# A change to a kernel

A Trainium2 kernel in raw Bass. Each change is traced through the code before it is run; then its result is given, and at the end why.

## The inputs

From the reference program:

~~~python
D_MODEL = 1024
BATCH = 1
SEQ = 512
DEPTH = 1
MLA_HEADS = 8
MLA_NOPE = 64
MLA_ROPE = 32
MLA_QK = MLA_NOPE + MLA_ROPE
MLA_V = 64
Q_LORA = 256
KV_LORA = 128
ROPE_THETA = 10000.0
Q_BLOCK = 128
RWKV_HEADS = 8
RWKV_HEAD = 64
RWKV_WIDTH = RWKV_HEADS * RWKV_HEAD
DECAY_LORA = 64
AAA_LORA = 64
GATE_LORA = 128
RWKV_SLAB = 3 * RWKV_WIDTH + DECAY_LORA + AAA_LORA + GATE_LORA
GN_EPS = 64e-5
IN_SIZES = (Q_LORA, KV_LORA, MLA_ROPE, RWKV_SLAB, D_MODEL, D_MODEL)
D_IN = sum(IN_SIZES)
N_EXPERTS = 32
TOP_K = 4
D_FF = D_MODEL
SWIGLU_LIMIT = 7.0
SWIGLU_ALPHA = 1.702
EXPERT_BLOCK = 128
NORM_EPS = 1e-6
kernel_name = 'hybrid_mla_rwkv7_moe_adaln'
~~~

The reference program's inputs, by name, type and shape:

~~~text
x: float32 [1, 512, 1024]
c: float32 [1, 1024]
positions: int32 [1, 512]
ada_w: float32 [1, 1024, 6144]
ada_b: float32 [1, 6144]
norm_mix_w: float32 [1, 1024]
norm_ffn_w: float32 [1, 1024]
w_in: float32 [1, 1024, 4256]
q_a_norm_w: float32 [1, 256]
w_q_up: float32 [1, 256, 768]
kv_a_norm_w: float32 [1, 128]
w_kv_up: float32 [1, 128, 1024]
q_norm_w: float32 [1, 96]
k_norm_w: float32 [1, 96]
w_o_mla: float32 [1, 512, 1024]
rwkv_mu: float32 [1, 1792]
rwkv_w0: float32 [1, 512]
rwkv_w2: float32 [1, 64, 512]
rwkv_a0: float32 [1, 512]
rwkv_a2: float32 [1, 64, 512]
rwkv_g2: float32 [1, 128, 512]
rwkv_k_k: float32 [1, 512]
rwkv_k_a: float32 [1, 512]
rwkv_r_k: float32 [1, 8, 64]
rwkv_ln_w: float32 [1, 512]
rwkv_ln_b: float32 [1, 512]
rwkv_w_o: float32 [1, 512, 1024]
w_out: float32 [1, 1024, 1024]
w_router: float32 [1, 1024, 32]
b_router: float32 [1, 32]
w_gate_up: float32 [1, 32, 1024, 2048]
b_gate_up: float32 [1, 32, 2048]
w_down: float32 [1, 32, 1024, 1024]
b_down: float32 [1, 32, 1024]
~~~

## The kernel

This version passes the check below. Parts that the changes do not touch are left out, as marked.

~~~python
import math
from contextlib import ExitStack
import concourse.bass as bass
from concourse import mybir
F32 = mybir.dt.float32
F32R = mybir.dt.float32r
BF16 = mybir.dt.bfloat16
I32 = mybir.dt.int32
U32 = mybir.dt.uint32
ALU = mybir.AluOpType
ACT = mybir.ActivationFunctionType
AX_X = mybir.AxisListType.X
P = 128
SEQ, D = 512, 1024
SBUF_END = 229344
NT, KD = SEQ // P, D // P
HEADS, NOPE, ROPE, DV = 8, 64, 32, 64
QK = NOPE + ROPE
HALF = ROPE // 2
Q_LORA, KV_LORA = 256, 128
WIDTH = 512
FT = WIDTH // P
# ... lines 23 to 28 left out
N_EXP, TOP_K, D_FF = 32, 4, 1024
# ... lines 30 to 33 left out
TURN_PARTS = (6.28125, 0.0019340515136718750, 6.283185307179586 - 6.28125 - 0.0019340515136718750)
JOBS = 64
# ... lines 36 to 42 stand in the diff
                  ("a0", 4), ("k_k", 4), ("k_a", 4), ("r_k", 4), ("ln_w", 4), ("ln_b", 4)):
    ROWS[_name] = (_n, _k)
    _n += _k
N_ROWS = _n
class Steps:
    def __init__(self, sem, names):
        self.sem, self.value, self.count = sem, {n: i + 1 for i, n in enumerate(names)}, 0
# ... lines 50 to 54 left out
    def at(self, name):
        return self.sem, self.value[name]
def names(fmt, n):
    return [fmt.format(i) for i in range(n)]
class Space:
    def __init__(self, nc, ctx, a):
        self.nc, self.ctx, self.a = nc, ctx, a
    def sb(self, ctx, **shapes):
        return [ctx.enter_context(self.nc.sbuf_tensor(f"sb_{name}", shape, dt)) for name, (shape, dt) in shapes.items()]
    def sem(self, ctx, name):
        return ctx.enter_context(self.nc.semaphore(name))
    def steps(self, ctx, name, order):
        return Steps(self.sem(ctx, name), order)
    def col(self, name, i=0):
        return self.cols[:, ROWS[name][0] + i:ROWS[name][0] + i + 1]
# ... lines 70 to 80 left out
LO, RKV, MLA, OA, OB, GA, GB, WOUT, N_CHUNKS = 0, 1, 4, 5, 6, 7, 9, 11, 13
# ... lines 82 to 88 left out
    chunk, at = (OA, OB)[j // KD], slice(P * (j % KD), P * (j % KD) + P)
    return slot(g, chunk)[:, :, at], g.o_hi[:, j % O_AHEAD, :, :], low_slot(g, chunk)[:, :, at]
def branch_hi(g, sc, j):
    raw, hi, _ = branch_piece(g, j)
    return sc.copy(hi, raw)
def branch_lo(g, ve, j):
    raw, hi, lo = branch_piece(g, j)
# ... lines 96 to 110 left out
        mm = te.matmul(out[STRIP * c:STRIP * c + STRIP, :], g.cond[:, k, :], w[:, 512 * c:512 * c + 512], start=(k == 0), stop=(k == KD - 1))
    return mm
STRIP = 32
# ... lines 114 to 125 left out
        vec = g.steps(ctx, "a_vec", ["rows", "zero", "cols", "cond", "rstd", "mod", "w_hi", "mcol", "gain"]
                      + [x for k in ks for x in [f"hx{k}"] + ([f"w_lo{k // 2}"] if k % 2 else [])])
        act = g.steps(ctx, "a_act", ["sig", "sq0", "sq1", "sq2", "sq3", "std"] + names("xn{}", NT) + names("h{}", KD))
        pe = g.steps(ctx, "a_pe", ["rows"] + names("k{}", 6) + names("t{}", HALF_K) + ["k6", "k7", "mcol"] + names("t{}", KD)[HALF_K:])
        ps = g.ps
# ... lines 131 to 287 left out
    for base in (0, -64):
        select(g.eye64[:, :], [[-1, 64]], ALU.not_equal, 1.0, base, 1)
    def copy_chunks(dst, src):
        for at in (slice(0, 64), slice(64, P)):
            step(pool.tensor_copy(dst[at, :], src[at, at]))
    whole = g.causal[:, :]
# ... lines 294 to 362 left out
        vec = g.steps(ctx, "b_vec", names("hl{}", KD) + ["not_mu", "w0", "w1", "w2", "l0", "l1"] + [x for i in f4 for x in (f"r{i}", f"w{i + 3}")] + ["late0"]
                      + [x for i in f4 for x in [f"k{i}", f"kk0{i}"] + ([f"w{i + 7}"])] + ["late1", "gain2"] + decay_names(0) + decay_names(1)
                      + ["nm", "rn", "w11", "v0"] + names("kk{}", 4) + forms(0) + ["wm"] + forms(1) + ["v1"] + decay_names(2) + forms(2) + ["v2", "v3"]
                      + decay_names(3) + forms(3) + names("bv{}", 4))
        block = ctx.enter_context(nc.Block())
        bank = {n: g.ps[j % BANKS] for j, n in enumerate(outs)}
# ... lines 369 to 644 left out
def phase_rwkv(nc, g):
    with ExitStack() as ctx:
        fts, pair = range(FT), range(2)
        UNITS = 2 * NT
# ... lines 649 to 652 left out
        (g.tok, g.square) = g.sb(ctx, tok=([P, 2, NT, 4, P], F32), square=([P, 2, SEQ], F32))
# ... lines 654 to 665 left out
        order = [f"gm{f}{r}" for r in pair for f in fts] + [f"tm{f}{t}" for t in range(NT) for f in fts] + names("tr{}", FT)
# ... lines 667 to 708 left out
        vec = g.steps(ctx, "c_vec", vec_names)
        block = ctx.enter_context(nc.Block())
        ps = g.ps
# ... lines 712 to 1062 left out
        prob = g.qk[:, 0, :, :].rearrange("p h n -> p (h n)").rearrange("p (a n) -> p a n", n=SEQ)
        cols_in = g.sem(ctx, "norm_cols_in")
        groups = [(t, h, n) for t, n in enumerate((4, 2, 1, 1)) for h in range(0, HEADS, n)]
        ts, units = range(NT), range(len(groups))
# ... lines 1067 to 1078 left out
        vec = g.steps(ctx, "d_vec", ["ones"] + names("yn{}", FT)
                      + [x for t in ts for x in [f"{n}{t}" for n in ("red", "c1_", "s2_", "c2_", "s1_", "o1_", "o2_", "rk", "k0_", "k1_", "kr_")]
                         + ([f"tq{t - 1}0", f"tq{t - 1}1", f"fr{t - 1}", f"fs{t - 1}"] if 0 < t < NT - 1 else []) + [f"rq{t}"]]
                      + ["mx0", "ng0", "mx1", "ng1", "tq30", "tq31", "fr2", "fs2", "fr3", "fs3"]
                      + [x for u in units for x in ([f"ov{u - 3}"] if u >= 3 else []) + ([f"mx{u}", f"ng{u}"] if u >= 2 else []) + ([f"rs{u - 1}"] if u else [])
                         + ([f"wl{AHEAD_AT.index(u - 1)}"] if u - 1 in AHEAD_AT else [])] + [f"rs{len(units) - 1}", f"ov{len(units) - 3}", f"ov{len(units) - 2}", f"ov{len(units) - 1}"])
# ... lines 1085 to 1095 left out
        ps = g.ps
        last = len(units) - 1
# ... lines 1098 to 1354 left out
        ks, ts = range(KD), range(NT)
# ... lines 1356 to 1358 left out
        through = [f"g{x}{2 * i + 1}" for x in "ab" for i in range(4)] + [f"w3{n}" for n in range(4)]
        pe = g.steps(ctx, "e_pe", tiles)
        js, fs = range(2 * KD), range(FT)
# ... lines 1362 to 1366 left out
        both = [x for i in ks[:-1] for x in ((f"gb{i}", f"m{i}") + ((f"p{6 + i // 2}",) if i % 2 else ()))] + ["s0", "gb7", "m7"]
        evens = [x for n in range(4) for t in ts for x in ([f"w{t}{n}", f"x_w{t}{n}"] + (["p11"] if (t, n) == (0, 2) else []))]
        vec = g.steps(ctx, "e_vec", names("ol{}", FT) + [f"wl{O_AHEAD}"] + names("yl{}", FT) + [x for j in js[O_AHEAD + 1:KD + O_AHEAD] for x in [f"wl{j}"] + ([f"p{j // 4 - 1}"] if j in (6, 10) else [])]
                      + [x for i in ks for x in [f"ob{i}"] + ([f"wl{KD + O_AHEAD + i}"] if O_AHEAD + i < KD else [])]
                      + [x for i in range(4) for x in (f"ga{2 * i}", f"ga{2 * i + 1}", f"p{i + 2}")] + both + names("s{}", 8)[1:] + ["p9", "p10"] + evens)
        block = ctx.enter_context(nc.Block())
        bank = {n: g.ps[(j + 4) % 8] for j, n in enumerate(tiles)}
# ... lines 1374 to 1593 left out
class Turns:
    def __init__(self, sem, order):
        self.sem, self.place, self.n, self.done, self.led = sem, {s: i + 1 for i, s in enumerate(order)}, len(order), 0, 0
# ... lines 1597 to 1601 left out
    def first(self, name):
# ... lines 1603 to 1606 left out
    def again(self):
        self.done = 0
    def at(self, name, turn):
        return self.sem, self.n * turn + (self.n + self.place[name])
    def before(self, name, turn):
        return self.sem, self.n * turn + self.place[name]
G, CAP = 3, 96
SLOTS, UP, DOWN = 12, 8, 4
SPARE = SLOTS - UP
BLOCKS = SEQ // CAP + 1
def load_up(g, sp, s, e, k):
    src = g.a["w_gate_up"][0][e, P * k:P * k + P, :]
    sp.dma_start(g.w_raw[:, s, :], src.rearrange("a p n -> p (a n)")).then_inc(g.raw_in[s], 16)
def load_down(g, sp, s, e, q, sem):
    src = g.a["w_down"][0][e, 2 * P * q:2 * P * q + 2 * P, :]
# ... lines 1622 to 1625 left out
    po.indirect_dma_start(out=g.x_slot[0:CAP, :], out_offset=None, in_=g.h2_rows[:, :], in_offset=bass.IndirectOffsetOnAxis(ap=at, axis=0),
                          bounds_check=SEQ - 1, oob_is_err=False).then_inc(g.x_in, 16)
def add_rows(g, po, at, sem):
    po.indirect_dma_start(out=g.out[0], out_offset=bass.IndirectOffsetOnAxis(ap=at, axis=0), in_=g.y[0:CAP, :], in_offset=None,
                          bounds_check=SEQ - 1, oob_is_err=False, compute_op=ALU.add).then_inc(sem, 16)
def phase_route(nc, g):
    with ExitStack() as ctx:
        area = g.w_raw[:, UP:SLOTS, :].rearrange("p a n -> p (a n)")
        h2 = area[:, 0:NT * D].rearrange("p (t d) -> p t d", t=NT)
        xT = area[:, NT * D:2 * NT * D].rearrange("p (k n) -> p k n", k=KD)
        (g.route_rows, g.top_i, g.slot_i, g.job_i, g.in_slot, g.in_job, g.in_prob, g.prob_hi, g.prob_lo, g.mask, g.ones_b, g.later_b,
# ... lines 1637 to 1642 stand in the diff
        wide_bias = g.bias[0:N_EXP, :, :].rearrange("p s n -> p (s n)")
        narrow_bias = g.bias[N_EXP:2 * N_EXP, 0, :]
        mask, block_sum, mask_one = g.mask, g.block_sum, rows[:, 256:384].rearrange("p (t e) -> p t e", t=NT)
        choice = rows[:, 512:1024].rearrange("p (t k e) -> p t k e", t=NT, k=TOP_K)
        chosen = rows[:, 1024:1536].rearrange("p (t k e) -> p t k e", t=NT, k=TOP_K)
        placed = rows[:, 1536:2048].rearrange("p (t k e) -> p t k e", t=NT, k=TOP_K)
        whole, part = (rows[:, 2048 + 128 * i:2176 + 128 * i].rearrange("p (t e) -> p t e", t=NT) for i in range(2))
        weight = g.weight
# ... lines 1651 to 1657 stand in the diff
        neg, total, inv = rows[:, 2776:2780], rows[:, 2780:2784], rows[:, 2784:2788]
        ex = rows[:, 2788:2804].rearrange("p (t k) -> p t k", t=NT)
        place, slot_f, job_f = (rows[:, 2804 + 16 * i:2820 + 16 * i] for i in range(3))
# ... lines 1661 to 1674 stand in the diff
        ps = g.ps
        @block.sync
        def _(sp):
            sp.dma_start(wide_bias, g.a["b_gate_up"][0][:, 0:512 * G]).then_inc(bias_in, 16)
            sp.dma_start(narrow_bias, g.a["b_gate_up"][0][:, 512 * G:]).then_inc(bias_in, 16)
            for t in ts:
                sp.dma_start(g.b_down[N_EXP * t:N_EXP * t + N_EXP, :], g.a["b_down"][0]).then_inc(down_in, 16)
# ... lines 1682 to 1685 left out
            sp.dma_start(g.bias_rows[:, 0:512 * G], wide_bias).then_inc(g.bias_out, 16)
            sp.dma_start(g.bias_rows[:, 512 * G:], narrow_bias).then_inc(g.bias_out, 16)
            sp.wait_ge(down_in, 16 * NT)
            sp.wait_ge(g.h2_out, 16 * NT)
            sp.wait_ge(*pe.at("lgT"))
            for k in ks[:4]:
# ... lines 1692 to 1697 stand in the diff
            po.wait_ge(*pool.at("x_slot"))
            po.wait_ge(g.h2_out, 16 * NT)
            po.wait_ge(*vec.at("tok"))
            gather_rows(g, po, g.row_of[0:CAP, 0:1])
            po.tensor_tensor(chosen, choice, wide(g.prob[:, :, :]), ALU.mult).then_inc(*pool("chosen"))
            po.wait_ge(*pool.at("chosen"))
            po.tensor_tensor(weight[:, :, :], chosen[:, :, 0, :], chosen[:, :, 1, :], ALU.add).then_inc(*pool("w1"))
# ... lines 1705 to 1708 left out
        def _(sc):
# ... lines 1710 to 1720 left out
            for part in (wide_bias, narrow_bias):
                up = part.rearrange("p (n a) -> p n a", a=2)[:, :, 1]
# ... lines 1723 to 1730 left out
        def _(te):
# ... lines 1732 to 1755 left out
            te.matmul(ps[2][:, 0:N_EXP], g.ones[0:1, :], c_row, start=True, stop=True).then_inc(*pe("cb"))
# ... lines 1757 to 1759 left out
            te.wait_ge(*vec.at("lgT"))
            te.wait_ge(*vec.at("merge"))
# ... lines 1762 to 1781 stand in the diff
            te.matmul(ps[7][:, 0:N_EXP], block_sum[0:N_EXP, :], g.later_b[0:N_EXP, 0:N_EXP], start=True, stop=True).then_inc(*pe("base"))
            te.wait_ge(*pool.at("no_slot"))
            for u in range(NT * TOP_K):
# ... lines 1785 to 1798 left out
        def _(ve):
            def then(ins, name):
                ins.then_inc(*vec(name))
                ve.wait_ge(*vec.at(name))
# ... lines 1803 to 1812 left out
            ve.tensor_copy(logitsT, ps[0][:, :]).then_inc(*vec("lgT"))
# ... lines 1814 to 1817 left out
            then(ve.tensor_tensor(logits, ps[2][:, 0:N_EXP].unsqueeze(1).broadcast_to([P, NT, N_EXP]), logits, ALU.add), "lg")
# ... lines 1819 to 1824 left out
            ve.tensor_copy(idx, g.top_i[:, :, 0:TOP_K]).then_inc(*vec("idx"))
            ve.tensor_scalar(neg, top[:, :, 0], -1.0, None, ALU.mult).then_inc(*vec("neg"))
            experts = g.iota_row[:, 0:N_EXP].unsqueeze(1).unsqueeze(1).broadcast_to([P, NT, TOP_K, N_EXP])
            ve.wait_ge(*vec.at("neg"))
            then(ve.tensor_tensor(choice, experts, wide(idx), ALU.is_equal), "choice")
# ... lines 1830 to 1838 stand in the diff
                then(ve.scalar_tensor_tensor(block_sum[:, :], counts, float(CAP * (i + 1)), block_sum[:, :], ALU.is_gt, ALU.add), f"b{i}")
            ve.wait_ge(*pe.at("rank"))
            in_expert = ps[1][:, 0:N_EXP * NT].rearrange("p (t e) -> p t e", t=NT)
            then(ve.tensor_scalar(part, in_expert, 1.0 / CAP, 0.5 / CAP - 0.5, ALU.mult, ALU.add), "part")
# ... lines 1843 to 1849 stand in the diff
            then(ve.tensor_tensor(rank, rank, part, ALU.add), "rank")
            then(ve.tensor_tensor(placed, choice, rank.unsqueeze(2).broadcast_to([P, NT, TOP_K, N_EXP]), ALU.mult), "placed")
            then(ve.tensor_reduce(place.rearrange("p (t k) -> p t k", t=NT), placed, AX_X, ALU.add), "place")
            then(ve.tensor_copy(g.place_i[:, :], place), "place_i")
            ve.tensor_scalar(g.slot_i[:, :], g.place_i[:, :], P - 1, None, ALU.bitwise_and).then_inc(*vec("slot_i"))
            then(ve.tensor_scalar(g.job_i[:, :], g.place_i[:, :], 7, None, ALU.logical_shift_right), "job_i")
            ve.tensor_copy(slot_f, g.slot_i[:, :]).then_inc(*vec("slot_f"))
            then(ve.tensor_copy(job_f, g.job_i[:, :]), "job_f")
            units = NT * TOP_K
            goal = g.goal[:, :, :].rearrange("p t k -> p (t k)")
# ... lines 1860 to 1868 left out
            then(ve.tensor_tensor(g.prob[:, :, :], ex, inv.unsqueeze(2).broadcast_to([P, NT, TOP_K]), ALU.mult), "prob")
            share = g.prob[:, :, :].rearrange("p t k -> p (t k)")
            then(ve.tensor_copy(g.prob_hi[:, :], share), "prob_hi")
            ve.tensor_tensor(g.prob_lo[:, :], share, g.prob_hi[:, :].bitcast(F32), ALU.subtract).then_inc(*vec("prob_lo"))
# ... lines 1873 to 1876 left out
            then(ve.tensor_scalar(job_end, ps[5][:, 0:64], g.iota_part[:, 0:1], float(N_EXP), ALU.subtract, ALU.add), "js")
            jobs = g.iota_row[:, 0:JOBS]
            ve.tensor_tensor(oh_lt, jobs, job_end, ALU.is_ge).then_inc(*vec("jg"))
            ve.wait_ge(*pe.at("tok"))
            then(ve.tensor_scalar(g.row_of[:, :], ps[0][:, 0:JOBS], float(EMPTY), None, ALU.add), "goal")
            ve.tensor_scalar(g.row_of[:, :], g.row_of[:, :], 2, None, ALU.logical_shift_right).then_inc(*vec("tok"))
            ve.wait_ge(*vec.at("prob_lo"))
            shares(1, g.prob_lo).then_inc(*vec("in_lo"))
# ... lines 1885 to 1891 stand in the diff
            ve.tensor_scalar(g.table[0:1, 0:1], ps[5][0:1, 64:65], -1.0, None, ALU.add).then_inc(*vec("nb"))
            then(ve.tensor_copy(g.prob_of[:, :], ps[2][:, 0:JOBS]), "prob0")
            ve.tensor_tensor(g.prob_of[:, :], g.prob_of[:, :], ps[2][:, JOBS:2 * JOBS], ALU.add).then_inc(*vec("prob_of"))
GATED_MAX = ALPHA * LIMIT / (1.0 + math.exp(-ALPHA * LIMIT))
def phase_experts(nc, g):
    with ExitStack() as ctx:
        (g.xT, g.bias_part, g.aT, g.row, g.tick, g.last_quarter, g.biased) = g.sb(ctx, xT=([P, KD, CAP], F32), bias_part=([P, 2, 512], F32), aT=([P, KD, CAP], F32), row=([P, 1], I32), tick=([P, 3], F32),
             last_quarter=([P, 512], F32), biased=([P, G, 512], F32))
        ts = range(NT)
        act_out, gated_c, up_c = (g.mod[:, i, 0:256 * G].rearrange("p (b n) -> p b n", b=G) for i in range(3))
        ps = g.ps
        up_bank, down_bank, turn_bank = ps[0:3], ps[3:6], ps[6:8]
        pe = Turns(g.sem(ctx, "m_pe"), ["tr0", "tr1", "xt0", "xt1"])
        act = Turns(g.sem(ctx, "m_act"), ["aT", "quarter", "xh", "gc0", "gc1", "gc2", "y"])
        vec = Turns(g.sem(ctx, "m_vec"), ["aT", "ad0", "ad1", "ad2", "uc0", "ac0", "uc1", "ac1", "uc2", "ac2", "row", "xl", "share", "goal", "yw", "y"])
# ... lines 1907 to 1909 left out
        last_in = [g.sem(ctx, f"last_in{q}") for q in range(DOWN)]
        last_stored = g.sem(ctx, "last_stored")
        ticked = g.sem(ctx, "ticked")
        x_in, y_out = g.x_in, g.sem(ctx, "y_out")
        first_pe = g.steps(ctx, "first_pe", ["xt0", "xt1", "wT", "bd0", "bd1", "xt2", "bd2"])
# ... lines 1915 to 1921 stand in the diff
        last_act = g.steps(ctx, "last_act", ["aT", "y"])
        last_vec = g.steps(ctx, "last_vec", ["aT", "share", "goal", "yw", "y"])
        out_set = g.sem(ctx, "out_set")
        gate = g.mod[:, 3, :]
# ... lines 1926 to 1928 left out
        def expert(eng, job):
            return eng.value_load(g.table[0:1, bass.ds(job + 1, 1)], min_val=0, max_val=N_EXP - 1)
# ... lines 1931 to 1936 left out
        def loaded(s, turn):
            return raw_in[s], 16 * turn + (16 if s >= UP else 32)
        def loaded_later(s, turn):
# ... lines 1940 to 1947 left out
        def _(sp):
            def rest_of_turn(turn, e, after):
# ... lines 1950 to 1952 left out
                for q in range(DOWN):
                    sp.wait_ge(*was_used(down_slot(q), turn))
# ... lines 1955 to 1961 stand in the diff
                sp.wait_ge(*first_vec.at(f"xb{NT + i}"))
                sp.dma_start(g.out[0, P * t:P * t + P, :], g.x[:, t, :]).then_inc(out_set, 16)
            def loads(turn, e, after, first=0):
                for k in range(first, SPARE):
                    sp.wait_ge(*was_used(up_slot(k), turn))
                    load_up(g, sp, up_slot(k), after, k)
                rest_of_turn(turn, e, after)
# ... lines 1969 to 1975 stand in the diff
            e = expert(sp, last)
            sp.wait_ge(g.row_in, 16 * last + 32)
            for q in range(DOWN):
                sp.wait_ge(*was_used(UP + q, last))
# ... lines 1980 to 1982 left out
        def _(te):
# ... lines 1984 to 1988 left out
            def up(s, k, raw=g.w_raw):
                first, last = k == 0, k == UP - 1
# ... lines 1991 to 1996 left out
            def down(s, q):
                for r in range(2):
                    first, last, k = q == 0 and r == 0, q == DOWN - 1 and r == 1, 2 * q + r
                    for j in range(G):
                        for c in range(G):
                            at = slice(STRIP * c, STRIP * c + STRIP)
# ... lines 2003 to 2008 stand in the diff
                te.wait_ge(*act.before("xh", turn))
                for b in range(G):
# ... lines 2011 to 2024 left out
            last = last_job(te)
# ... lines 2026 to 2044 left out
            te.wait_ge(x_in, 32)
# ... lines 2046 to 2052 stand in the diff
                for k in range(UP):
                    if k == AHEAD:
                        activations_turned(turn, pe)
                    if k < from_kept:
                        te.wait_ge(kept_in[k], 16)
                        up(k, k, kept).then_inc(used[up_slot(k)], 1)
                    else:
                        te.wait_ge(*loaded(up_slot(k), turn))
                        up(up_slot(k), k).then_inc(used[up_slot(k)], 1)
                te.wait_ge(x_in, 16 * turn + 48)
                te.wait_ge(*act.at("aT", turn))
                te.wait_ge(*vec.at("aT", turn))
                for i in range(2):
                    features(i).then_inc(*pe(f"xt{i}"))
                te.wait_ge(*act.before("y", turn))
                te.wait_ge(*vec.before("y", turn))
                te.wait_ge(*first_vec.at("gb7"))
# ... lines 2070 to 2080 stand in the diff
            te.wait_ge(*act.before("y", last))
            te.wait_ge(*vec.before("y", last))
            for q in range(DOWN):
# ... lines 2084 to 2087 left out
        def _(sc):
# ... lines 2089 to 2098 left out
            def gated(b):
                gate = g.biased[:, b, :].rearrange("p (n a) -> p n a", a=2)[:, :, 0]
# ... lines 2101 to 2105 left out
            last = last_job(sc)
# ... lines 2107 to 2113 left out
            quarter().then_inc(*act.first("quarter"))
            load_bias(g, sc, slice(1, 2))
            sc.wait_ge(*first_pe.at("xt2"))
            features_copy().then_inc(*act.first("xh"))
# ... lines 2118 to 2124 stand in the diff
                sc.wait_ge(*vec.before("ad2", turn))
                quarter().then_inc(*act("quarter"))
                load_bias(g, sc, bass.ds(expert(sc, turn + 2), 1))
# ... lines 2128 to 2130 left out
                for b in range(G):
                    sc.wait_ge(*vec.at(f"ad{b}", turn))
                    gated(b).then_inc(*act(f"gc{b}"))
# ... lines 2134 to 2139 stand in the diff
            sc.wait_ge(*last_pe.at("d"))
            rows().then_inc(*last_act("y"))
        @block.gpsimd
        def _(po):
            def tick(i):
                po.tensor_tensor(g.tick[:, i:i + 1], g.ones[:, 0:1], g.ones[:, 0:1], ALU.mult).then_inc(ticked, 1)
            def spread():
                po.partition_broadcast(g.bias[:, :, :].rearrange("p b n -> p (b n)"), g.bias_row[0:1, 0:512 * G])
                return po.partition_broadcast(g.last_quarter[:, :], g.bias_row[0:1, 512 * G:])
            last = last_job(po)
            po.wait_ge(g.row_in, 16)
            spread().then_inc(*pool.credit())
            po.wait_ge(*first_vec.at("y"))
            add_rows(g, po, g.row_of[0:CAP, JOBS - 1:JOBS], y_out)
            po.wait_ge(*first_pe.at("xt1"))
# ... lines 2155 to 2183 stand in the diff
                tick(1)
                add_rows(g, po, g.row_now[0:CAP, 0:1], y_out)
# ... lines 2186 to 2188 left out
        def _(ve):
# ... lines 2190 to 2208 left out
            def goal(job):
                return ve.tensor_scalar(g.row_now[:, :], g.row_of[:, job], 0, None, ALU.add)
            def shared(at, rows):
                return ve.scalar_tensor_tensor(g.y[0:CAP, at], rows, g.prob_now[0:CAP, 0:1], gate[0:CAP, at], ALU.mult, ALU.mult)
            def wide_rows():
# ... lines 2214 to 2216 left out
            def turned_rows():
# ... lines 2218 to 2224 left out
            last = last_job(ve)
# ... lines 2226 to 2239 left out
            for b in range(G):
                added(b).then_inc(*vec.first(f"ad{b}"))
            for b in range(G):
                ve.wait_ge(*act.before(f"gc{b}", 0))
                clipped(b).then_inc(*vec.first(f"uc{b}"))
                ve.wait_ge(*vec.before(f"uc{b}", 0))
                activated(b).then_inc(*vec.first(f"ac{b}"))
# ... lines 2247 to 2253 stand in the diff
                ve.wait_ge(*done(UP_DONE, turn))
                for b in range(G):
# ... lines 2256 to 2265 left out
                share(bass.ds(turn, 1)).then_inc(*vec("share"))
                goal(bass.ds(turn, 1)).then_inc(*vec("goal"))
                ve.wait_ge(*vec.at("share", turn))
                ve.wait_ge(*done(DOWN_DONE, turn))
                wide_rows().then_inc(*vec("yw"))
# ... lines 2271 to 2276 stand in the diff
            share(bass.ds(last, 1)).then_inc(*last_vec("share"))
            goal(bass.ds(last, 1)).then_inc(*last_vec("goal"))
            ve.wait_ge(*last_vec.at("share"))
            ve.wait_ge(*last_pe.at("d"))
            wide_rows().then_inc(*last_vec("yw"))
# ... lines 2282 to 2284 left out
def decoder_layer(nc, a, out):
    with ExitStack() as ctx:
# ... lines 2287 to 2289 left out
        (g.x, g.mod, g.cols, g.eps, g.ones, g.ident, g.head_ones, g.later, g.iota_row, g.iota_part, g.goal, g.b_router,
         g.w_router, g.w_gain, g.mod_cols, g.squares) = g.sb(ctx, x=([P, NT, D], F32), mod=([P, 4, D], F32), cols=([P, N_ROWS], F32), eps=([P, 2], F32),
             ones=([P, P], F32), ident=([P, P], F32), head_ones=([P, P], F32), later=([P, P], F32),
             iota_row=([P, P], F32), iota_part=([P, 1], F32), goal=([P, NT, TOP_K], F32), b_router=([P, N_EXP], F32),
# ... lines 2294 to 2301 left out
        with ExitStack() as mixer:
            ring_at = SBUF_END - nc.sbuf_bytes_remaining
            (g.ring, g.yT, g.Bt, g.gate, g.AR) = g.sb(mixer, ring=([P, RING, 4096], F32), yT=([P, FT, SEQ], F32), Bt=([P, FT, SEQ], F32),
                                                      gate=([P, FT, SEQ], F32), AR=([P, FT, NT, 2, P], F32))
# ... lines 2306 to 2326 left out
            (g.mla_in, g.tab, g.kr, g.small, g.ss2) = g.sb(mixer, mla_in=([P, NT, MLA_IN], F32),
                 tab=([P, 4, NT, HALF], F32), kr=([P, NT, ROPE], F32), small=([P, 6, NT], F32), ss2=([P, 2, NT], F32))
            g.up_in = g.sem(mixer, "up_weights_in")
            g.lo_out = g.sem(mixer, "h_lo_out")
            first = g.ring[:, OB % RING, :]
# ... lines 2332 to 2354 left out
        with ExitStack() as moe:
            assert SBUF_END - nc.sbuf_bytes_remaining == ring_at
            (g.w_space, g.bias, g.b_down, g.job_of, g.table, g.prob_of, g.row_of, g.place_i, g.prob, g.wT, g.weight, g.unused, g.x_slot, g.y, g.row_now,
             g.prob_now, g.bias_row) = g.sb(
                moe, w_space=([P, SLOTS, 2048], F32), bias=([P, G, 512], F32), b_down=([P, D], F32), job_of=([P, JOBS], F32),
                table=([1, JOBS + 1], I32), prob_of=([P, JOBS], F32), row_of=([P, JOBS], I32), place_i=([P, NT * TOP_K], I32), prob=([P, NT, TOP_K], F32),
# ... lines 2361 to 2387 left out
~~~

## The check

Each version is built for the chip and then run in the instruction-level simulator with its race detector on. The run must end, and the outputs must be finite and agree with the reference within bounds. A version can fail by a data race, a semaphore race, a deadlock, NaN or inf, wrong values, a read of memory that it has not written, or a refusal by the build. The simulator fills memory that was never written with NaN and refuses most reads of bytes that still belong to an earlier tile.

## Change 1, to the kernel above

~~~diff
--- before.py
+++ after.py
@@ -36,7 +36,9 @@
 EMPTY = 2 * SEQ * TOP_K
 RING = 3
 O_AHEAD = 3
-LEAST_JOBS, MOST_JOBS = N_EXP, N_EXP + (SEQ * TOP_K) // (96 + 1)
+LEAST_JOBS, MOST_JOBS = N_EXP, N_EXP + (SEQ * TOP_K) // 80
+PAIRS = 14
+LARGE, FIXED = N_EXP - PAIRS, 3
 ROWS = {}
 _n = 0
 for _name, _k in (("c", 8), ("norm_mix_w", 8), ("q_a_norm_w", 2), ("kv_a_norm_w", 1), ("mu", NMU), ("w0", 4),
@@ -1637,6 +1639,8 @@
          g.fourfold, g.block_sum) = g.sb(ctx, route_rows=([P, NT * D + 256], F32), top_i=([P, NT, 8], U32), slot_i=([P, NT * TOP_K], I32), job_i=([P, NT * TOP_K], I32),
              in_slot=([P, NT * TOP_K, P], F32R), in_job=([P, NT * TOP_K, JOBS], F32R), in_prob=([P, NT * TOP_K, 2, JOBS], F32R), prob_hi=([P, NT * TOP_K], F32R), prob_lo=([P, NT * TOP_K], F32R),
              mask=([P, NT, 4, N_EXP], BF16), ones_b=([P, P], BF16), later_b=([P, P], BF16), fourfold=([N_EXP, P], BF16), block_sum=([P, P], BF16))
+        (key_bias, key_row, order_col, less_b, place_b, short_b, beats, ranked) = g.sb(ctx, key_bias=([P, N_EXP], F32), key_row=([P, N_EXP], F32), order_col=([P, 8], F32), less_b=([P, N_EXP], BF16),
+             place_b=([P, P], BF16), short_b=([P, P], BF16), beats=([P, N_EXP], BF16), ranked=([P, 4, N_EXP], BF16))
         rows = g.route_rows[:, :]
         job_end, oh_lt = (rows[:, 64 * i:64 * i + 64] for i in range(2))
         merge = rows[:, 128:160]
@@ -1651,7 +1655,7 @@
         logits = rows[:, 2432:2560].rearrange("p (t e) -> p t e", t=NT)
         rank = rows[:, 2560:2688].rearrange("p (t e) -> p t e", t=NT)
         base = rows[:, 2688:2720]
-        home, over = rows[:, 2900:2932], rows[:, 2932:2964]
+        over = rows[:, 2932:2964]
         ss, rstd = rows[:, 2720:2724], rows[:, 2724:2728]
         top = rows[:, 2728:2760].rearrange("p (t k) -> p t k", t=NT)
         idx = rows[:, 2760:2776].rearrange("p (t k) -> p t k", t=NT)
@@ -1661,14 +1665,14 @@
         c_row, logitsT = rows[0:1, 2868:2900], rows[:, 3072:3584]
         in_job = rows[:, 3072:4096].rearrange("p (u j) -> p u j", j=JOBS)
         ts, ks = range(NT), range(KD)
-        pe = g.steps(ctx, "f_pe", names("h{}", KD) + ["c", "cb", "lgT", "lg", "count", "rank", "js", "base", "tok", "prob_of", "table", "total"])
+        pe = g.steps(ctx, "f_pe", names("h{}", KD) + ["c", "cb", "lgT", "lg", "ahead", "order", "count", "rank", "js", "base", "tok", "prob_of", "table", "total"])
         act = g.steps(ctx, "f_act", ["std"] + [f"h{k}" for k in ks[1::2]] + ["ones_b", "later_b"] + names("xr{}", NT) + ["bias_up"] + names("ex{}", NT))
         vec = g.steps(ctx, "f_vec", ["ss"] + [f"h{k}" for k in ks[0::2]] + ["rstd", "merge", "c", "lgT", "lg0", "lg"]
                       + names("max{}", NT) + names("mi{}", NT) + ["idx", "neg", "choice", "mask", "mask2", "later4",
-                         "home", "over", "b0", "b1", "b2", "b3", "b4", "part", "whole", "spread", "home_at", "base", "extra", "rank", "placed", "place", "place_i", "slot_i", "job_i", "slot_f", "job_f"]
+                         "over", "beats", "ranked", "place_col", "b0", "b1", "b2", "b3", "b4", "part", "whole", "spread", "home_at", "over_at", "base", "extra", "rank", "placed", "place", "place_i", "slot_i", "job_i", "slot_f", "job_f"]
                       + [f"{x}{h}" for h in range(2) for x in ("in_slot", "in_job", "in_tok")]
-                      + ["inv", "prob", "prob_hi", "prob_lo", "in_hi", "js", "jg", "goal", "tok", "in_lo", "je", "lt", "more", "table", "tab", "nb", "prob0", "prob_of"])
-        pool = g.steps(ctx, "f_pool", ["no_slot", "x_slot", "chosen", "w1", "w2", "weight"])
+                      + ["inv", "prob", "prob_hi", "prob_lo", "in_hi", "js", "jg", "goal", "tok", "in_lo", "je", "lt", "more", "home", "table", "tab", "nb", "prob0", "prob_of"])
+        pool = g.steps(ctx, "f_pool", names("o{}", 14) + ["orders", "no_slot", "x_slot", "chosen", "w1", "w2", "weight"])
         bias_in, down_in = g.sem(ctx, "bias_in"), g.sem(ctx, "down_in")
         wide = lambda x: x.unsqueeze(3).broadcast_to([P, NT, TOP_K, N_EXP])
         block = ctx.enter_context(nc.Block())
@@ -1692,6 +1696,29 @@
                 load_up(g, sp, UP + k, slice(1, 2), k)
         @block.gpsimd
         def _(po):
+            rank_col = g.iota_part[0:N_EXP, 0:1]
+            col = lambda i: order_col[0:N_EXP, i:i + 1]
+            made = iter(range(14))
+            def then(ins):
+                name = f"o{next(made)}"
+                ins.then_inc(*pool(name))
+                po.wait_ge(*pool.at(name))
+            then(po.memset(less_b[:, :], -1.0))
+            then(po.tensor_scalar(key_row[0:N_EXP, :], g.iota_row[0:N_EXP, 0:N_EXP], -4.0 * SEQ, FIXED * 4.0 * SEQ, ALU.mult, ALU.add))
+            then(po.tensor_scalar(key_row[0:N_EXP, :], key_row[0:N_EXP, :], 0.0, 0.5, ALU.max, ALU.add))
+            then(po.tensor_tensor(key_bias[0:N_EXP, :], g.later[0:N_EXP, 0:N_EXP], key_row[0:N_EXP, :], ALU.subtract))
+            then(po.tensor_scalar(col(0), rank_col, -4.0 * SEQ, FIXED * 4.0 * SEQ, ALU.mult, ALU.add))
+            then(po.tensor_scalar(col(1), col(0), 0.0, 0.0, ALU.max, ALU.add))
+            then(po.tensor_tensor(key_bias[0:N_EXP, :], key_bias[0:N_EXP, :], col(1).broadcast_to([N_EXP, N_EXP]), ALU.add))
+            then(po.tensor_scalar(col(2), rank_col, -1.0, float(PAIRS), ALU.add, ALU.min))
+            then(po.tensor_tensor(col(2), col(2), rank_col, ALU.add))
+            then(po.tensor_scalar(col(2), col(2), 0.0, float(P), ALU.max, ALU.mult))
+            then(po.tensor_scalar(col(4), rank_col, LARGE - 0.5, 0.0, ALU.is_gt, ALU.add))
+            then(po.tensor_scalar(col(5), rank_col, float(P), -P * (2.0 * LARGE + PAIRS - 2), ALU.mult, ALU.add))
+            then(po.tensor_tensor(col(5), col(4), col(5), ALU.mult))
+            then(po.tensor_tensor(col(2), col(2), col(5), ALU.add))
+            po.tensor_copy(place_b[0:N_EXP, :], col(2).broadcast_to([N_EXP, P]))
+            po.tensor_scalar(short_b[0:N_EXP, :], col(4).broadcast_to([N_EXP, P]), float(STRIP), 0.0, ALU.mult, ALU.add).then_inc(*pool("orders"))
             po.memset(g.in_slot[:, :, CAP:P].bitcast(F32), 0.0).then_inc(*pool("no_slot"))
             po.wait_ge(*pool.at("no_slot"))
             po.memset(g.x_slot[:, :], 0.0).then_inc(*pool("x_slot"))
@@ -1762,20 +1789,30 @@
             for t in ts:
                 mm = te.matmul(ps[3][:, N_EXP * t:N_EXP * t + N_EXP], logitsT[:, P * t:P * t + P], merge, start=True, stop=True)
             mm.then_inc(*pe("lg"))
-            def rank(t):
-                for s in range(t + 1):
-                    mm = te.matmul(ps[1][:, N_EXP * t:N_EXP * t + N_EXP], g.later_b[:, :] if s == t else g.ones_b[:, :], mask[:, s, 0, :],
-                                   start=(s == 0), stop=(s == t))
-                return mm
+            def rank():
+                te.matmul(ps[1][:, 0:P], g.later_b[:, :], mask[:, :, 0, :], start=True, stop=False)
+                for t in ts[:-1]:
+                    n = NT - 1 - t
+                    te.matmul(ps[1][:, N_EXP * (t + 1):P], g.ones_b[:, :], mask[:, t, 0, :].unsqueeze(1).broadcast_to([P, n, N_EXP]), start=False, stop=False)
             keep_busy(18)
             te.wait_ge(*vec.at("mask2"))
             te.wait_ge(*act.at("later_b"))
             for t in ts:
-                mm = te.matmul(ps[4][:, 0:P], mask[:, t, :, :].rearrange("p a e -> p (a e)"), g.ones_b[:, :], start=(t == 0), stop=(t == NT - 1))
-            mm.then_inc(*pe("count"))
+                mm = te.matmul(ps[4][:, 0:P], mask[:, t, :, :].rearrange("p a e -> p (a e)"), g.ones_b[:, :], start=(t == 0), stop=False)
+            te.wait_ge(*pool.at("orders"))
             for t in ts:
-                mm = rank(t)
-            mm.then_inc(*pe("rank"))
+                te.matmul(ps[6][0:N_EXP, 64:64 + N_EXP], mask[:, t, 0, :], g.ones_b[:, 0:N_EXP], start=(t == 0), stop=False)
+                te.matmul(ps[6][0:N_EXP, 64:64 + N_EXP], less_b[:, :], mask[:, t, 0, :], start=False, stop=False)
+            te.matmul(ps[6][0:N_EXP, 64:64 + N_EXP], g.ident[0:N_EXP, 0:N_EXP], key_bias[0:N_EXP, :], start=False, stop=True).then_inc(*pe("ahead"))
+            rank()
+            te.wait_ge(*vec.at("beats"))
+            te.matmul(ps[6][0:N_EXP, 128:128 + N_EXP], g.ones_b[0:N_EXP, 0:N_EXP], beats[0:N_EXP, :], start=True, stop=True).then_inc(*pe("order"))
+            te.wait_ge(*vec.at("ranked"))
+            by_expert = ranked[0:N_EXP, :, :].rearrange("p a e -> p (a e)")
+            te.matmul(ps[4][:, 0:P], by_expert, short_b[0:N_EXP, :], start=False, stop=True)
+            te.matmul(ps[3][0:N_EXP, P:P + 1], ranked[0:N_EXP, 0, :], place_b[0:N_EXP, 0:1], start=True, stop=True).then_inc(*pe("count"))
+            te.matmul(ps[1][:, 0:P], short_b[0:N_EXP, :], by_expert, start=False, stop=True)
+            te.matmul(ps[2][:, 0:N_EXP], place_b[0:N_EXP, :], ranked[0:N_EXP, 0, :], start=True, stop=True).then_inc(*pe("rank"))
             keep_busy(5)
             te.wait_ge(*vec.at("b4"))
             te.matmul(ps[5][:, 0:64], g.fourfold[:, :], block_sum[0:N_EXP, 0:64], start=True, stop=True).then_inc(*pe("js"))
@@ -1830,9 +1867,13 @@
             then(ve.tensor_reduce(mask_one, choice.rearrange("p t k e -> p t e k"), AX_X, ALU.add), "mask")
             ve.tensor_copy(mask[:, :, :, :], mask_one.unsqueeze(2).broadcast_to([P, NT, 4, N_EXP])).then_inc(*vec("mask2"))
             ve.tensor_copy(g.fourfold[:, :].rearrange("p (a e) -> p a e", a=4), g.later[0:N_EXP, 0:N_EXP].unsqueeze(1).broadcast_to([N_EXP, 4, N_EXP])).then_inc(*vec("later4"))
-            ve.tensor_scalar(home, g.iota_row[:, 0:N_EXP], float(P), None, ALU.mult).then_inc(*vec("home"))
-            ve.tensor_scalar(over, g.iota_row[:, 0:N_EXP], -2.0 * P, float(P * (N_EXP - 1)), ALU.mult, ALU.add).then_inc(*vec("over"))
+            ve.tensor_scalar(over, g.iota_row[:, 0:N_EXP], -1.0 * P, float(P * (N_EXP - 1)), ALU.mult, ALU.add).then_inc(*vec("over"))
+            ve.wait_ge(*pe.at("ahead"))
+            ve.tensor_scalar(beats[0:N_EXP, :], ps[6][0:N_EXP, 64:64 + N_EXP], 0.0, None, ALU.is_gt).then_inc(*vec("beats"))
+            ve.wait_ge(*pe.at("order"))
+            ve.tensor_scalar(ranked[0:N_EXP, :, :], ps[6][0:N_EXP, 128:128 + N_EXP].unsqueeze(1).broadcast_to([N_EXP, 4, N_EXP]), g.iota_part[0:N_EXP, 0:1], None, ALU.is_equal).then_inc(*vec("ranked"))
             ve.wait_ge(*pe.at("count"))
+            ve.tensor_scalar(order_col[0:N_EXP, 6:7], ps[3][0:N_EXP, P:P + 1], 1.0 / P, None, ALU.mult).then_inc(*vec("place_col"))
             counts = ps[4][:, 0:P]
             then(ve.tensor_scalar(block_sum[:, :], counts, float(CAP), 1.0, ALU.is_gt, ALU.add), "b0")
             for i in range(1, BLOCKS - 1):
@@ -1843,7 +1884,9 @@
             then(ve.tensor_scalar(whole, part, ROUND, ROUND, ALU.add, ALU.subtract), "whole")
             each = lambda row: row.unsqueeze(1).broadcast_to([P, NT, N_EXP])
             then(ve.scalar_tensor_tensor(part, whole, float(P - CAP), in_expert, ALU.mult, ALU.add), "spread")
+            home = ps[2][:, 0:N_EXP]
             ve.tensor_tensor(part, part, each(home), ALU.add).then_inc(*vec("home_at"))
+            then(ve.tensor_tensor(over, over, home, ALU.subtract), "over_at")
             ve.wait_ge(*pe.at("base"))
             then(ve.scalar_tensor_tensor(base, ps[7][:, 0:N_EXP], float(P), over, ALU.mult, ALU.add), "base")
             then(ve.scalar_tensor_tensor(rank, whole, 0.5, each(base), ALU.is_gt, ALU.mult), "extra")
@@ -1885,7 +1928,8 @@
             then(ve.scalar_tensor_tensor(job_end, job_end, -1.0, block_sum[:, 0:64], ALU.add, ALU.add), "je")
             then(ve.tensor_tensor(job_end, jobs, job_end, ALU.is_lt), "lt")
             then(ve.tensor_tensor(g.job_of[:, :], oh_lt, job_end, ALU.mult), "more")
-            ve.tensor_tensor(g.job_of[:, :], g.job_of[:, :], g.ident[:, 0:JOBS], ALU.add).then_inc(*vec("table"))
+            then(ve.tensor_scalar(oh_lt[0:N_EXP, :], jobs[0:N_EXP, :], order_col[0:N_EXP, 6:7], None, ALU.is_equal), "home")
+            ve.tensor_tensor(g.job_of[0:N_EXP, :], g.job_of[0:N_EXP, :], oh_lt[0:N_EXP, :], ALU.add).then_inc(*vec("table"))
             ve.wait_ge(*pe.at("table"))
             ve.tensor_copy(g.table[0:1, 1:1 + JOBS], ps[6][0:1, 0:JOBS]).then_inc(*vec("tab"))
             ve.wait_ge(*pe.at("total"))
@@ -1915,7 +1959,7 @@
         first_act = g.steps(ctx, "first_act", ["xh", "wT"])
         first_vec = g.steps(ctx, "first_vec", ["y", "xl"] + [x for i in range(2 * NT) for x in (f"gb{i}", f"xb{i}")])
         AHEAD = 2
-        KEPT_TURN, KEPT = 19, 3
+        KEPT_TURN, KEPT = FIXED - 1, 3
         kept = ctx.enter_context(nc.sbuf_tensor("sb_kept", [P, KEPT, 2048], F32))
         kept_in = [g.sem(ctx, f"kept_in{k}") for k in range(KEPT)]
         last_pe = g.steps(ctx, "last_pe", ["tr0", "tr1", "d"])
@@ -1955,7 +1999,7 @@
                     load_down(g, sp, down_slot(q), e, q, raw_in[down_slot(q)])
             last = last_job(sp)
             for k in range(KEPT):
-                src = g.a["w_gate_up"][0][KEPT_TURN + 1:KEPT_TURN + 2, P * k:P * k + P, :]
+                src = g.a["w_gate_up"][0][FIXED - 1:FIXED, P * k:P * k + P, :]
                 sp.dma_start(kept[:, k, :], src.rearrange("a p n -> p (a n)")).then_inc(kept_in[k], 16)
             rest_of_turn(0, slice(0, 1), slice(1, 2))
             for i, (t, n) in enumerate(bias_units[NT:]):
@@ -1969,7 +2013,7 @@
             with sp.Fori(1, KEPT_TURN) as turn:
                 e, after = expert(sp, turn), expert(sp, turn + 1)
                 loads(turn, bass.ds(e, 1), bass.ds(after, 1))
-            loads(KEPT_TURN, slice(KEPT_TURN, KEPT_TURN + 1), slice(KEPT_TURN + 1, KEPT_TURN + 2), KEPT)
+            loads(KEPT_TURN, bass.ds(expert(sp, KEPT_TURN), 1), slice(FIXED - 1, FIXED), KEPT)
             with sp.Fori(KEPT_TURN + 1, last) as turn:
                 e, after = expert(sp, turn), expert(sp, turn + 1)
                 loads(turn, bass.ds(e, 1), bass.ds(after, 1))
@@ -2003,6 +2047,23 @@
                             te.matmul(down_bank[j][at, 0:256], g.aT[:, k, at], g.w_raw[:, s, 1024 * r + 256 * j:1024 * r + 256 * j + 256], start=first, stop=last)
                         mm = te.matmul(down_bank[j][CAP:P, 0:256], g.aT[:, k, STRIP * j:STRIP * j + STRIP], g.w_raw[:, s, 1024 * r + 256 * G:1024 * r + 1024],
                                        start=first, stop=last)
+                return mm
+            places = ((0, 1), (2, 0), (1, 2), (0, 1))
+            def up_short(s, k, raw=g.w_raw):
+                first, last = k == 0, k == UP - 1
+                a, b = slice(STRIP, 2 * STRIP), slice(2 * STRIP, CAP)
+                for group in (((0, 0, a, 0), (0, 1, b, 0), (1, 2, a, 1), (0, 3, a, 3)), ((1, 0, b, 1), (2, 1, a, 2), (2, 2, b, 2), (1, 3, b, 3))):
+                    for bank, c, tokens, n in group:
+                        mm = te.matmul(up_bank[bank][STRIP * c:STRIP * c + STRIP, :], g.xT[:, k, tokens], raw[:, s, 512 * n:512 * n + 512], start=first, stop=last)
+                return mm
+            def down_short(s, q):
+                for r in range(2):
+                    first, last, k = q == 0 and r == 0, q == DOWN - 1 and r == 1, 2 * q + r
+                    a, b = (g.aT[:, k, STRIP * c:STRIP * c + STRIP] for c in places[k // 2])
+                    for j in range(2):
+                        for c, tokens, n in ((0, a, j + 2), (1, a, j), (2, b, j), (3, b, j + 2)):
+                            at = 1024 * r + 256 * n
+                            mm = te.matmul(down_bank[j][STRIP * c:STRIP * c + STRIP, 0:256], tokens, g.w_raw[:, s, at:at + 256], start=first, stop=last)
                 return mm
             def activations_turned(turn, marks):
                 te.wait_ge(*vec.before("ac1", turn))
@@ -2046,7 +2107,7 @@
             features(0).then_inc(*first_pe("xt2"))
             features(1).then_inc(*pe.credit())
             bias_down(2)
-            def job(turn, loaded, from_kept=0):
+            def job(turn, loaded, up, down, from_kept=0):
                 pe.again()
                 te.wait_ge(*vec.before("ad2", turn))
                 te.wait_ge(*act.before("xh", turn))
@@ -2070,11 +2131,14 @@
                 for q in range(DOWN):
                     te.wait_ge(*loaded(down_slot(q), turn))
                     down(down_slot(q), q).then_inc(used[down_slot(q)], 1)
-            with te.Fori(0, KEPT_TURN) as turn:
-                job(turn, loaded)
-            job(KEPT_TURN, loaded, KEPT)
-            with te.Fori(KEPT_TURN + 1, last) as turn:
-                job(turn, loaded_later)
+            job(0, loaded, up, down)
+            job(1, loaded, up_short, down)
+            job(KEPT_TURN, loaded, up, down_short, KEPT)
+            with te.Fori(KEPT_TURN + 1, 2 * PAIRS + 1, 2) as turn:
+                job(turn, loaded_later, up_short, down)
+                job(turn + 1, loaded_later, up, down_short)
+            with te.Fori(2 * PAIRS + 1, last) as turn:
+                job(turn, loaded_later, up, down)
             activations_turned(last, last_pe)
             te.wait_ge(*last_act.at("aT"))
             te.wait_ge(*last_vec.at("aT"))
@@ -2118,7 +2182,13 @@
             for b in range(G):
                 sc.wait_ge(*vec.before(f"ad{b}", 0))
                 gated(b).then_inc(*act.first(f"gc{b}" if b < G - 1 else "y"))
-            with sc.Fori(0, last) as turn:
+            def short_rows():
+                for c, tokens in ((0, 1), (3, 2)):
+                    for j in range(2):
+                        mm = sc.copy(g.y[STRIP * tokens:STRIP * tokens + STRIP, 256 * (j + 2):256 * (j + 2) + 256], down_bank[j][STRIP * c:STRIP * c + STRIP, 0:256])
+                return mm
+            def turn_of(turn, rows):
+                act.again()
                 sc.wait_ge(*pe.at("tr0", turn))
                 turned_copy().then_inc(*act("aT"))
                 sc.wait_ge(*pool.at("spread", turn))
@@ -2134,6 +2204,12 @@
                 sc.wait_ge(*vec.at("share", turn))
                 sc.wait_ge(*done(DOWN_DONE, turn))
                 rows().then_inc(*act("y"))
+            turn_of(0, rows)
+            with sc.Fori(1, 2 * PAIRS + 1, 2) as turn:
+                turn_of(turn, rows)
+                turn_of(turn + 1, short_rows)
+            with sc.Fori(2 * PAIRS + 1, last) as turn:
+                turn_of(turn, rows)
             sc.wait_ge(*last_pe.at("tr0"))
             turned_copy().then_inc(*last_act("aT"))
             sc.wait_ge(*last_vec.at("share"))
@@ -2155,29 +2231,32 @@
             gather_rows(g, po, g.row_of[0:CAP, 1:2])
             po.wait_ge(*pe.credit())
             gather_rows(g, po, g.row_of[0:CAP, 2:3])
-            def turn_of_rows(turn):
+            STATIC = LEAST_JOBS - 2
+            for turn in range(STATIC):
+                pool.again()
                 po.wait_ge(g.row_in, 16 * turn + 32)
                 po.wait_ge(*vec.before("ad2", turn))
                 po.wait_ge(*act.before("quarter", turn))
                 spread().then_inc(*pool("spread"))
+                if turn == STATIC - 1:
+                    po.wait_ge(ticked, 1)
+                    tick(2)
                 po.wait_ge(*vec.at("row", turn))
                 gather_rows(g, po, g.row[0:CAP, 0:1])
                 po.wait_ge(*vec.at("y", turn))
+                if turn == 0:
+                    po.wait_ge(out_set, 16 * NT)
                 add_rows(g, po, g.row_now[0:CAP, 0:1], y_out)
-            po.wait_ge(out_set, 16 * NT)
-            for turn in range(LEAST_JOBS - 2):
-                pool.again()
-                turn_of_rows(turn)
-            with po.Fori(LEAST_JOBS - 2, last) as turn:
+            with po.Fori(STATIC, last) as turn:
                 pool.again()
                 po.wait_ge(g.row_in, 16 * turn + 32)
                 po.wait_ge(*vec.before("ad2", turn))
                 po.wait_ge(*act.before("quarter", turn))
-                po.wait_ge(ticked, 3 * turn + 1 - 3 * (LEAST_JOBS - 2))
+                po.wait_ge(ticked, 3 * turn + 2 - 3 * STATIC)
                 tick(2)
                 spread().then_inc(*pool("spread"))
                 po.wait_ge(*vec.at("row", turn))
-                po.wait_ge(ticked, 3 * turn + 2 - 3 * (LEAST_JOBS - 2))
+                po.wait_ge(ticked, 3 * turn + 3 - 3 * STATIC)
                 tick(0)
                 gather_rows(g, po, g.row[0:CAP, 0:1])
                 po.wait_ge(*vec.at("y", turn))
@@ -2247,7 +2326,17 @@
             ve.wait_ge(*pe.credit())
             features_copy().then_inc(*vec.first("y"))
             biases(2)
-            with ve.Fori(0, last) as turn:
+            def short_wide_rows():
+                for j in range(2):
+                    for c in range(1, G):
+                        rows, at = slice(STRIP * c, STRIP * c + STRIP), slice(256 * j, 256 * j + 256)
+                        mm = ve.scalar_tensor_tensor(g.y[rows, at], down_bank[j][rows, 0:256], g.prob_now[rows, 0:1], gate[rows, at], ALU.mult, ALU.mult)
+                return mm
+            def short_turned_rows():
+                at = slice(512, D)
+                return shared(at, g.y[0:CAP, at])
+            def turn_of(turn, wide_rows, turned_rows):
+                vec.again()
                 ve.wait_ge(*pe.at("tr1", turn))
                 turned_copy().then_inc(*vec("aT"))
                 ve.wait_ge(*act.at("quarter", turn))
@@ -2271,6 +2360,12 @@
                 ve.wait_ge(*vec.at("yw", turn))
                 ve.wait_ge(*act.at("y", turn))
                 turned_rows().then_inc(*vec("y"))
+            turn_of(0, wide_rows, turned_rows)
+            with ve.Fori(1, 2 * PAIRS + 1, 2) as turn:
+                turn_of(turn, wide_rows, turned_rows)
+                turn_of(turn + 1, short_wide_rows, short_turned_rows)
+            with ve.Fori(2 * PAIRS + 1, last) as turn:
+                turn_of(turn, wide_rows, turned_rows)
             ve.wait_ge(*last_pe.at("tr1"))
             turned_copy().then_inc(*last_vec("aT"))
             ve.wait_ge(y_out, 16 * last + 16)
~~~

### Trace

1. Hunks in order.
- Constants: `MOST_JOBS` 53 to 57; `PAIRS`=14, `LARGE`=18, `FIXED`=3.
- New SBUF tiles `key_bias`, `key_row`, `order_col`, `less_b`, `place_b`, `short_b`, `beats`, `ranked`.
- `home` leaves `rows`.
- New step names on `f_pe`, `f_vec` and `f_pool`.
- GpSimd builds the order tables.
- TensorE: new `rank()`, new groups in `ps[6]`, `ps[3]`, `ps[2]`; `ps[4]` and `ps[1]` close later.
- VectorE: `over`, `beats`, `ranked`, `place_col`, `over_at`, `home`.
- `KEPT_TURN` 19 to 2, with its loads.
- `up_short`, `down_short`, paired loops on TensorE, ScalarE and VectorE.
- GpSimd turn loop: `out_set` wait moved, an extra `tick(2)`, new `ticked` values.

2. Step lists. `f_pe` order ahead, order, count, rank, js matches the code. `f_vec` order over, beats, ranked, place_col, b0 … home_at, over_at, base … more, home, table matches. GpSimd makes 14 `then` calls (memset, three key-row, three more for the key bias, seven column steps) for `names("o{}", 14)`. The chain orders → ahead → beats → order → ranked → count has no cycle.

3. GpSimd tables. All operands are in SBUF. Columns 0, 1, 2, 4, 5 are each written before their read, with `po.wait_ge(*pool.at(name))` between steps. `place_b` has no increment of its own; "orders" rides on the next instruction, `short_b`, over the same partitions 0..31. The Trainium skill, "GPSIMD Engine Reference", says a core serves its own 16 partitions of each instruction and starts the next when its share is done, so the same two cores write `place_b` first. Whether the race detector grants that order is not stated; possible race, unproven.
Values of col(2)/128, rank r: r=0 gives max(−1,0)=0; r=1: 1; r=2: 3; r=14: 27; r=15..17: 29, 30, 31; r=18: 32+(18−48)=2; r=19: 4; r=31: 45−17=28. This is a permutation of 0..31; short experts take the even jobs 2..28. Multiples of 128 up to 31·128 are exact in bf16.

4. Key. `ps[6][i, j]` = count_i − count_j + later[i,j] − max(6144−2048j,0) − 0.5 + max(6144−2048i,0). Column sums of `beats` give the rank of j; experts 0, 1, 2 get ranks 0, 1, 2, so jobs 0, 1, 3. Job 3 is expert 2, matching `slice(FIXED - 1, FIXED)` for `kept`, used in `job(KEPT_TURN, …)`, whose `up` serves job 3. The tie-break depends on `g.later`, whose filling is left out.

5. PSUM groups. The Trainium skill, "PSUM — Partial Sum Buffer": a start clears the bits of the whole bank on the quadrants written. `ps[4]` starts once at t=0 and closes at "count" with no other start in that bank in the printed lines. `ps[1]` starts with columns 0..127, and the later adds are `start=False`. In `ps[6]` the "order" start comes after `te.wait_ge(*vec.at("beats"))`, so the key is already read. `ps[3]` column 128 is written after "ranked", long after the "lg" reads. `ps[2]` home is written after "ranked"; the later "prob_of" write into `ps[2]` depends on in_prob steps that follow "over_at", with those waits left out. Reads "place_col" (`ps[3]`) and counts (`ps[4]`) after "count" run beside TensorE writes to `ps[1]`, `ps[2]`: different banks. The target of `keep_busy` is left out.

6. `over`: written at "over", read at "over_at" after several `then` waits on later values of the same semaphore; closed by `ve.wait_ge(*vec.at(name))` at "b0". `over_at` has one PSUM input. `order_col[:, 6:7]` is written at "place_col" and read at "home" after many waits. `oh_lt` is overwritten only after `then(..., "more")`. A short expert gets +32 on count and rank, so its slots begin at 32; jobs at most 32 + (2048+448)/97 = 57, under 64.

7. Loop coverage. TensorE: turns 0, 1, 2, pairs (3,4) … (27,28), then 29..last−1 with last ≥ 31. ScalarE and VectorE: 0, pairs (1,2) … (27,28), then 29 on. Short `up` at odd turns (job turn+1 even), short `down` at even turns 2..28: consistent with step 3.

8. Short layout. `up_short` writes bank0: a0, b0, –, a3; bank1: b1, –, a1, b3; bank2: –, a2, b2, –. Correction: bank0 strip 2 is not written, since (1,2,a,1) goes to bank 1. Written strips: bank0 {0,1,3}, bank1 {0,2,3}, bank2 {1,2}. Chunk 0: a,b at strips (0,1); chunk 1: (2,0); chunk 2: (1,2); chunk 3: strip 3 of banks 0, 1, turning to (0,1). All four match `places`. Unwritten strips hold earlier turns' finite sums and feed only `aT` columns that `down_short` skips. `down_short` leaves chunk j at strips 1, 2 and chunk j+2 at strips 0 (a), 3 (b); `short_rows` copies (0→rows 32), (3→rows 64). Rows 0..31 of `y` are stale but map to empty slots, dropped by `bounds_check`.

9. PSUM sharing in short turns. `short_rows` (ScalarE) reads strips 0, 3 of `down_bank[0..1]`; `short_wide_rows` (VectorE) reads strips 1, 2 of the same banks, both after DOWN_DONE. Different quadrants of a bank are allowed concurrently, and the earlier layout also put rows `CAP:P` in those banks. `y` writes are columns 512.. against 0..511, and `short_turned_rows` follows `ve.wait_ge(*act.at("y", turn))`. The ScalarE overwrite of `y` follows `sc.wait_ge(*vec.at("share", turn))`; the per-turn `y_out` wait before share is left out.

10. `ticked`. STATIC=30. One increment evidently comes from left-out lines before the loop (old first wait was 1). Turn 29: wait 1, `tick(2)` → 2. Turn 30: wait 2, `tick(2)` → 3; wait 3, `tick(0)` → 4; `tick(1)` → 5. Turn 31: wait 5, → 6; wait 6. The two printed waits each equal the full count. Between `po.wait_ge(*vec.at("y", turn))` and `tick(1)` the hunk ends; by line count (hunk ends at old 2183, `tick(1)` follows directly) no third `ticked` wait is printed, so none is left with a stale value. Is `tick(1)` ordered after `tick(0)`? Different columns, and the next wait needs both.

11. `out_set` now waited at turn 0 just before `add_rows`; still ahead of that add. Removing it from before `spread` removes only an incidental order: `spread` keeps its `row_in`, "ad2" and "quarter" waits.

12. Sync loads: `Fori(1, 2)` one trip, then `loads(2, …, KEPT)` skips k<3, which TensorE reads from `kept`. `used` still increments per k.

13. Weighing. No certain fault follows from the printed lines: layouts, permutation and semaphore counts agree. Remaining risks, in order: the unincremented `place_b` copy, builder limits on broadcast moving operands or registers, same-bank reads. The riskiest new access is the `ps[6]` "order" start over the key group, closed by `te.wait_ge(*vec.at("beats"))`. The forecast is a pass.

Verdict before the run: it passes the check (chance of passing: 57 in 100).

### Result

The version passed the check. It also gave the right result on a Trainium2 chip.

## Why change 1 passed

A near version failed with a data race:

~~~text
PsumBankConflict: PSUM bank conflict (core 0): DVE READ(bank7) and the earlier PE WRITE(bank7) both use PSUM bank 7, partitions 0-31, and nothing orders them: the earlier instruction is PE instruction #3998 and engine DVE is only synchronized with PE instructions through #3996.
Prior Instruction I-7055 :  PE Matmult out=[dt.float32@bank7_set+128:[[512, 128], [1, 32]]] in=[dt.bfloat16@sb_ranked_set:[[128, 32], [1, 32]], dt.bfloat16@sb_place_b_set:[[128, 32], [1, 128]]] start_tensor_calc=True stop_tensor_calc=True tile_size=(32, 128) tile_position=(0, 0)  update:S[f_pe]++1
[cut]
~~~

From that version to this one (the hunks that bear on the fault; one other is left out):

~~~diff
--- before.py
+++ after.py
@@ -1811,7 +1811,7 @@
             by_expert = ranked[0:N_EXP, :, :].rearrange("p a e -> p (a e)")
             te.matmul(ps[4][:, 0:P], by_expert, short_b[0:N_EXP, :], start=False, stop=True)
-            te.matmul(ps[7][0:N_EXP, 64:65], ranked[0:N_EXP, 0, :], place_b[0:N_EXP, 0:1], start=True, stop=True).then_inc(*pe("count"))
+            te.matmul(ps[3][0:N_EXP, P:P + 1], ranked[0:N_EXP, 0, :], place_b[0:N_EXP, 0:1], start=True, stop=True).then_inc(*pe("count"))
             te.matmul(ps[1][:, 0:P], short_b[0:N_EXP, :], by_expert, start=False, stop=True)
-            te.matmul(ps[7][:, 128:128 + N_EXP], place_b[0:N_EXP, :], ranked[0:N_EXP, 0, :], start=True, stop=True).then_inc(*pe("rank"))
+            te.matmul(ps[2][:, 0:N_EXP], place_b[0:N_EXP, :], ranked[0:N_EXP, 0, :], start=True, stop=True).then_inc(*pe("rank"))
             keep_busy(5)
             te.wait_ge(*vec.at("b4"))
@@ -1874,5 +1874,5 @@
             ve.tensor_scalar(ranked[0:N_EXP, :, :], ps[6][0:N_EXP, 128:128 + N_EXP].unsqueeze(1).broadcast_to([N_EXP, 4, N_EXP]), g.iota_part[0:N_EXP, 0:1], None, ALU.is_equal).then_inc(*vec("ranked"))
             ve.wait_ge(*pe.at("count"))
-            ve.tensor_scalar(order_col[0:N_EXP, 6:7], ps[7][0:N_EXP, 64:65], 1.0 / P, None, ALU.mult).then_inc(*vec("place_col"))
+            ve.tensor_scalar(order_col[0:N_EXP, 6:7], ps[3][0:N_EXP, P:P + 1], 1.0 / P, None, ALU.mult).then_inc(*vec("place_col"))
             counts = ps[4][:, 0:P]
             then(ve.tensor_scalar(block_sum[:, :], counts, float(CAP), 1.0, ALU.is_gt, ALU.add), "b0")
@@ -1885,5 +1885,5 @@
             each = lambda row: row.unsqueeze(1).broadcast_to([P, NT, N_EXP])
             then(ve.scalar_tensor_tensor(part, whole, float(P - CAP), in_expert, ALU.mult, ALU.add), "spread")
-            home = ps[7][:, 128:128 + N_EXP]
+            home = ps[2][:, 0:N_EXP]
             ve.tensor_tensor(part, part, each(home), ALU.add).then_inc(*vec("home_at"))
             then(ve.tensor_tensor(over, over, home, ALU.subtract), "over_at")
~~~

The tightest place is the choice of PSUM banks for the two new small matmuls. After `ve.wait_ge(*pe.at("count"))`, VectorE reads the "place_col" source and `counts`. TensorE meanwhile issues the `ps[1]` add and the "rank" matmul with no wait on VectorE. The Trainium skill, "PSUM — Partial Sum Buffer", gives the rule: two engines must not touch one bank × 32-partition quadrant at once, even at disjoint columns. Here the reads go to `ps[3][0:N_EXP, P:P + 1]` and `ps[4]`, the writes to `ps[1]` and `ps[2][:, 0:N_EXP]`: four different banks.

The near version put both outputs in bank 7: column 64 for "count", columns 128..159 for "rank". Its message names the writer: I-7055, `bank7_set+128`, 128 partitions × 32 columns, operands `ranked` and `place_b`, which is the "rank" matmul. The reader is not printed, but the only bank-7 read between the VectorE waits on "count" and "rank" is `ve.tensor_scalar(order_col[0:N_EXP, 6:7], ps[7][0:N_EXP, 64:65], ...)`: partitions 0-31 match, and synchronization through #3996 fits "count", two matmuls before #3998.

The `home` reads need no new wait, since `ve.wait_ge(*pe.at("rank"))` precedes them. In the near version `home` also shared bank 7 with the "base" matmul; that pair was not run to a report.

The trace in hindsight. Step 5 decided it: "place_col" and counts "run beside TensorE writes to `ps[1]`, `ps[2]`: different banks". Step 8's "Correction" mends nothing: its first list already marked bank 0 strip 2 as unwritten. The pass settles the unincremented `place_b` copy (step 3) for the checker, the broadcast moving operands and the registers, and the quadrant-split reads of step 9. Steps resting on left-out lines: 4 (`g.later`), 5 (`keep_busy` target, "prob_of" waits), 8 (how the strips are turned into `aT` columns), 9 (`y_out` wait). Step 10 guessed the first `ticked` increment. Step 13 ranked the `ps[6]` start as riskiest, but the near version's failure points at the bank choice for "count" and "rank".

To carry over. When a change adds a small matmul output to a PSUM bank, list every VectorE or ScalarE read released by an earlier TensorE step. Check that no matmul issued after that step writes the same bank × quadrant without waiting for that read, since disjoint columns do not separate them.
